# A change to a kernel

A Trainium2 kernel in Tile. Each change is traced through the code before it is run; then its result is given, and at the end why.

## The inputs

From the reference program:

~~~python
D_MODEL = 1024
BATCH = 1
SEQ = 256
DEPTH = 2
DEC_BATCH = 8
DEC_SEQ = 1
PAST_LEN = 1024
PAGE_SIZE = 128
F32 = jnp.float32
RET_HEADS = 4
RET_DK = 128
RET_DV = 128
RET_CHUNK = 128
ROPE_BASE = 10000.0
SSD_HEADS = 16
SSD_HEAD_DIM = 64
SSD_GROUPS = 2
SSD_STATE = 128
SSD_CONV = 4
SSD_CHUNK = 128
SSD_INNER = SSD_HEADS * SSD_HEAD_DIM
SSD_CONV_DIM = SSD_INNER + 2 * SSD_GROUPS * SSD_STATE
SWA_Q_HEADS = 8
SWA_KV_HEADS = 2
SWA_HEAD_DIM = 64
WINDOW = 128
SWA_QBLK = 128
N_BUCKETS = 32
BUCKET_MAX_DIST = 128
D_FF = ((8 * D_MODEL // 3 + 255) // 256) * 256
ALPHA = (2 * DEPTH) ** 0.25
BETA = (8 * DEPTH) ** -0.25
EPS = 1e-5
IN_SIZES = (RET_HEADS * RET_DK, RET_HEADS * RET_DK, RET_HEADS * RET_DV, RET_HEADS * RET_DV,
            SSD_INNER, SSD_CONV_DIM, SSD_HEADS,
            SWA_Q_HEADS * SWA_HEAD_DIM, SWA_KV_HEADS * SWA_HEAD_DIM, SWA_KV_HEADS * SWA_HEAD_DIM,
            3 * D_MODEL)
N_IN = sum(IN_SIZES)
~~~

The reference program's inputs, by name, type and shape:

~~~text
x_prompt: float32 [1, 256, 1024]
x_sample: float32 [8, 1, 1024]
state_ret: float32 [2, 8, 4, 128, 128]
state_ssm: float32 [2, 8, 16, 64, 128]
state_conv: float32 [2, 8, 3, 1536]
cache_swa_k: float32 [2, 8, 128, 2, 64]
cache_swa_v: float32 [2, 8, 128, 2, 64]
w_in: float32 [2, 1024, 8464]
conv_w: float32 [2, 4, 1536]
conv_b: float32 [2, 1536]
dt_bias: float32 [2, 16]
a_log: float32 [2, 16]
d_skip: float32 [2, 16]
ssd_norm_w: float32 [2, 1024]
sinks: float32 [2, 8]
rel_bias: float32 [32, 8]
w_br_ret: float32 [2, 512, 1024]
w_br_ssd: float32 [2, 1024, 1024]
w_br_swa: float32 [2, 512, 1024]
w_out: float32 [2, 1024, 1024]
ln1_g: float32 [2, 1024]
ln1_b: float32 [2, 1024]
ln2_g: float32 [2, 1024]
ln2_b: float32 [2, 1024]
w_ffn_gate: float32 [2, 1024, 2816]
w_ffn_up: float32 [2, 1024, 2816]
w_ffn_down: float32 [2, 2816, 1024]
~~~

## The kernel

This version passes the check below. Parts that the changes do not touch are left out, as marked.

~~~python
import math
from contextlib import ExitStack, nullcontext
import numpy as np
import concourse.bass as bass
import concourse.tile as tile
from concourse import mybir
from concourse._compat import with_exitstack
F32 = mybir.dt.float32
F32R = mybir.dt.float32r
AF = mybir.ActivationFunctionType
ALU = mybir.AluOpType
AX = mybir.AxisListType
PSUM = bass.MemoryType.PSUM
DRAM = bass.MemoryType.DRAM
D = 1024
DEPTH = 2
SEQ = 256
NS = 8
T = SEQ + NS
KB = D // 128
N_IN = 8464
D_FF = 2816
KF = D_FF // 128
ALPHA = (2 * DEPTH) ** 0.25
EPS = 1e-5
PAST = 1024
NEG = -1e30
RSCALE = 128**-0.5
CONV = 1536
QR, KR, VR, GR, ZZ, XBC, DT, QC, KC, GATE = 0, 512, 1024, 1536, 2048, 3072, 4608, 4624, 5136, 5392
def _bucket(dist):
    n, mx = 32, 128
    e = n // 2
    df = np.maximum(dist, 1).astype(np.float32)
    large = e + (np.log(df / np.float32(e)) / np.float32(math.log(mx / e)) * np.float32(n - e)).astype(np.int32)
    return np.where(dist < e, dist, np.minimum(large, n - 1))
# ... lines 37 to 42 left out
    half = 64
# ... lines 44 to 53 left out
    lg = np.log(1.0 - 2.0 ** (-5.0 - np.arange(4)))
# ... lines 55 to 83 left out
    off, cols, at = {}, [], 0
# ... lines 85 to 91 left out
_CST, _OFF = _constants()
LOG_GAMMA = [math.log(1.0 - 2.0 ** (-5.0 - h)) for h in range(4)]
class Kern:
    def __init__(self, ctx, tc, a):
        self.ctx, self.tc, self.nc, self.a = ctx, tc, tc.nc, a
        self.last, self.after = {}, ()
        E = ctx.enter_context
        self.cp = E(tc.tile_pool(name="cp", bufs=1))
        self.xp = E(tc.tile_pool(name="xp", bufs=1))
        self.wp = E(tc.tile_pool(name="wp", bufs=4))
        self.wps, self.nstrip = [self.wp], 0
        self.hp = E(tc.tile_pool(name="hp", bufs=3))
        self.gp = E(tc.tile_pool(name="gp", bufs=4))
        self.psg = E(tc.tile_pool(name="psg", bufs=4, space=PSUM))
        self.psm = E(tc.tile_pool(name="psm", bufs=4, space=PSUM))
        self.dp = E(tc.tile_pool(name="dp", bufs=2, space=DRAM))
    def mm(self, out, lhsT, rhs, start=True, stop=True):
        return self.nc.tensor.matmul(out, lhsT, rhs, start=start, stop=stop).ins
    def tr(self, out, in_):
        k = in_.shape[0]
        self.nc.tensor.transpose(out, in_, self.c("ident")[:k, :k])
    def c(self, name):
        at, n = _OFF[name]
        return self.cst[:, at : at + n]
    def act(self, out, in_, func=AF.Copy, bias=None, scale=1.0, accum=None):
        kw = {}
        if bias is not None:
            kw["bias"] = bias
        if accum is not None:
            kw["accum_out"] = accum
        i = self.nc.scalar.activation(out=out, in_=in_, func=func, scale=scale, **kw)
        self.last[func] = i.ins
        return i.ins
    def tt(self, out, a, b, op):
        return self.nc.vector.tensor_tensor(out=out, in0=a, in1=b, op=op).ins
    def mul(self, out, a, b):
        self.tt(out, a, b, ALU.mult)
    def add(self, out, a, b):
        self.tt(out, a, b, ALU.add)
    def sub(self, out, a, b):
        self.tt(out, a, b, ALU.subtract)
    def stt(self, out, a, s, b, op0, op1):
        return self.nc.vector.scalar_tensor_tensor(out=out, in0=a, scalar=s, in1=b, op0=op0, op1=op1).ins
    def ts(self, out, a, s1, op0, s2=None, op1=None):
        kw = {"op1": op1} if op1 is not None else {}
        self.nc.vector.tensor_scalar(out=out, in0=a, scalar1=s1, scalar2=s2, op0=op0, **kw)
    def dma(self, out, in_):
        return self.nc.gpsimd.dma_start(out, in_).ins
    def ld(self, out, in_):
        self.nc.sync.dma_start(out, in_)
    def pm(self, name):
        return self.psm.tile([128, 512], F32, tag="m", name=name)
    def pg(self, name):
        return self.psg.tile([128, 512], F32, tag="g", name=name)
    def strip(self, pieces, shape, name):
        pool = self.wps[self.nstrip % len(self.wps)]
        self.nstrip += 1
        t = pool.tile([128, 2048], F32, tag="w", bufs=4 if pool is self.wp else 2, name=name)
# ... lines 150 to 154 left out
        for lo, hi, ap in pieces:
# ... lines 156 to 161 left out
    def wsplit(self, raw, shape):
        n = int(np.prod(shape))
        h = self.hp.tile([128, 1024], F32R, tag="wh", name="wh")
        l = self.hp.tile([128, 1024], F32R, tag="wl", name="wl")
        spec = {2: "p (a b) -> p a b", 3: "p (a b c) -> p a b c"}[len(shape)]
        kw = dict(zip("abc", shape))
        kw.pop("abc"[len(shape) - 1])
        hv, lv = h[:, :n].rearrange(spec, **kw), l[:, :n].rearrange(spec, **kw)
        hf = h[:, :n].bitcast(F32).rearrange(spec, **kw)
        self.act(hv, raw)
        self.sub(lv, raw, hf)
        if len(shape) == 3:
            hv = h[:, :n].rearrange("p (a b) -> p a b", a=shape[0])
            lv = l[:, :n].rearrange("p (a b) -> p a b", a=shape[0])
        return hv, lv
    def mm3(self, ps, wh, wl, xh, xl, first, last):
        self.mm(ps, wh, xh, first, False)
        self.mm(ps, wh, xl, False, False)
        self.mm(ps, wl, xh, False, last)
    def xsplit(self, h, l, src):
        self.act(h, src)
        self.sub(l, src, h.bitcast(F32))
    def gemm(self, w, x, ps, first=True, last=True):
        wh, wl = w
        n = len(x)
        for k in range(n):
            self.mm3(ps, wh[:, k], wl[:, k], x[k][0], x[k][1], first and k == 0, last and k == n - 1)
    def gemm_kouter(self, ws, x, pss):
        n = len(x)
        for k in range(n):
            for (wh, wl), ps in zip(ws, pss):
                self.mm3(ps, wh[:, k], wl[:, k], x[k][0], x[k][1], k == 0, k == n - 1)
    def load_x(self):
        nc, a, cp = self.nc, self.a, self.cp
        keep = _OFF["flip"][0]
        self.cst = cp.tile([128, keep], F32, name="cst")
        nc.sync.dma_start(self.cst[:, 0:128], a["cst"][:, 0:128])
        self.xb = [self.xp.tile([128, KB, T + 2], F32R, name=f"x{c}") for c in "hl"]
# ... lines 200 to 203 left out
        nc.sync.dma_start(xt[0], a["x_prompt"][0, 0:128])
        nc.sync.dma_start(xt[1], a["x_prompt"][0, 128:256])
        nc.sync.dma_start(xs, a["x_sample"][:, 0])
        for k in range(KB):
            ps = self.pm("ps_x")
            for c in range(2):
                self.tr(ps[:, c * 128 : (c + 1) * 128], xt[c][:, k * 128 : (k + 1) * 128])
            self.tr(ps[:, SEQ:T], xs[:, k * 128 : (k + 1) * 128])
            self.xsplit(*self.x[k], ps[:, :T])
        self.eps = cp.tile([128, 2], F32, name="eps")
        self.neg = cp.tile([128, 128], F32R, name="neg")
# ... lines 215 to 217 left out
    def load_const(self):
        nc, a = self.nc, self.a
        keep = _OFF["flip"][0]
        nc.sync.dma_start(self.cst[:, 128:], a["cst"][:, 128:keep])
        self.cs0 = self.T2("cs0")[:, : _CST.shape[1] - keep]
        nc.sync.dma_start(self.cs0, a["cst"][:, keep:])
        self.par = [None] * DEPTH
    def params(self, l):
        nc, a, cp = self.nc, self.a, self.cp
        rows = self.T2("par_rows")[:100, :128]
        q = nc.sync.dma_start
        q(rows[0:48], a["conv_w"][l].rearrange("t (b c) -> (t b) c", c=128))
        q(rows[48:60], a["conv_b"][l].rearrange("(b c) -> b c", c=128))
        for n, nm in enumerate(("ln1_g", "ln1_b", "ln2_g", "ln2_b", "ssd_norm_w")):
            q(rows[60 + 8 * n : 68 + 8 * n], a[nm][l].rearrange("(b c) -> b c", c=128))
        ps = self.pm("ps_par")
        self.tr(ps[:, :100], rows)
        t = cp.tile([128, 100], F32, name=f"par{l}")
        self.act(t[:, :60], ps[:, :60], scale=0.5)
        self.act(t[:, 60:], ps[:, 60:100])
        hd = cp.tile([128, 16 + 16 + 8 + 8], F32, name=f"head{l}")
        q(hd[:, 0:16], a["dt_bias"][l].partition_broadcast(128))
        q(hd[:, 16:32], a["a_log"][l].partition_broadcast(128))
        for s in range(2):
            q(
                hd[s * 64 : s * 64 + 64, 32:40],
                a["d_skip"][l].rearrange("(h s) -> s h", s=2)[s].partition_broadcast(64),
            )
        q(hd[:, 40:48], a["sinks"][l].partition_broadcast(128))
        self.act(hd[:, 16:32], hd[:, 16:32], AF.Exp)
        self.par[l] = (t, hd)
    def bias_table(self):
        nc, a, cs0 = self.nc, self.a, self.cs0
        flip, oh, sel = cs0[:, 0:128], cs0[:32, 128:257], cs0[:8, 257:321]
        rb = self.S([32, 8], "rb")
        nc.sync.dma_start(rb, a["rel_bias"])
        yield
        row = self.T2("brow")[:8, :385]
        nc.gpsimd.memset(row[:, :383], NEG)
        nc.sync.dma_start(row[:, 383:385], a["sinks"].rearrange("l h -> h l"))
        ps = self.pm("ps_rb")
        self.mm(ps[:8, :129], rb, oh)
        nc.vector.tensor_copy(out=row[:, 127:256], in_=ps[:8, :129])
        self.bias_s = self.cp.tile([64, 131], F32, name="bias_s")
        ps = self.pm("ps_bs")
        self.mm(ps[:64, :129], sel, row[:, 127:256])
        self.mm(ps[:64, 129:131], sel, row[:, 383:385])
        self.act(self.bias_s, ps[:64, :131])
        scr = self.dp.tile([8, 383], F32, name="scr_bias")
        self.ld(scr, row[:, :383])
        self.bias = self.dp.tile([128, 8, 256], F32, name="bias")
        for _ in range(4):
            yield
        for half in range(2):
            rev = self.T4("brev")[:, :1024]
            self.ld(
                rev.rearrange("p (h j) -> p h j", h=4),
                bass.AP(tensor=scr.tensor, offset=scr.offset + half * 4 * 383, ap=[[1, 128], [383, 4], [1, 256]]),
            )
            fw = self.T4("bfw")[:, :1024]
            for n in range(2):
                ps = self.pm("ps_flip")
                self.mm(ps, flip, rev[:, n * 512 : (n + 1) * 512])
                self.act(fw[:, n * 512 : (n + 1) * 512], ps)
            self.ld(self.bias[:, half * 4 : half * 4 + 4], fw.rearrange("p (h j) -> p h j", h=4))
            yield
    def ln_start(self, l, which):
        self.lnp = self.par[l][0], 60 + 16 * which
        par, g0 = self.lnp
        gb = par[:, g0 : g0 + 16].rearrange("p (b k) -> p k b", b=2)
        h, lo = (t[:, :, T : T + 2] for t in self.xb)
        self.nc.vector.tensor_copy(out=h, in_=gb)
        self.sub(lo, gb, h.bitcast(F32))
        with self.tc.issue_after(self.last[AF.Tanh]):
            self.act(self.rs[:, 0:1], self.eps[:, 0:1], AF.Sqrt)
    def residual(self, m, ps, final=False):
        z, (h, lo) = self.z, self.x[m]
        par, g0 = self.lnp
        self.stt(z[m], h.bitcast(F32), ALPHA, ps, ALU.mult, ALU.add)
        self.stt(z[m], lo.bitcast(F32), ALPHA, z[m], ALU.mult, ALU.add)
        if m == 0:
            self.z0 = self.gp.tile([128, T], F32R, tag="z0", bufs=1, name="z0")
            self.act(self.z0, z[0])
            pc = self.pm("ps_c")
            self.shift(pc[:, :T], True)
            self.add(z[0], z[0], pc[:, :T])
            self.pvar = self.pm("ps_var")
        elif m == 1:
            self.s1 = self.gp.tile([128, T], F32, tag="s1", bufs=1, name="s1")
            self.add(self.s1, z[0], z[1])
        else:
            self.add(self.s1, self.s1, z[m])
        sq = self.gp.tile([128, T], F32, tag="t", name="sq")
        self.act(sq, z[m], AF.Square)
        self.mm(self.pvar[:, :T], self.c("ones"), sq, m == 0, m == KB - 1)
        if not final:
            g = par[:, g0 + m : g0 + m + 1]
            self.act(h, z[m], AF.Copy, scale=g)
            self.stt(lo, z[m], g, h.bitcast(F32), ALU.mult, ALU.subtract)
    def shift(self, ps, first=False):
        self.mm(ps, self.neg, self.z0, first, True)
    def ln_stats(self):
        gp = self.gp
        ps = self.pm("ps_mu")
        self.mu_mm = self.mm(ps[:, :T], self.c("ones"), self.s1)
        nmu = self.nmu = gp.tile([128, T], F32, tag="s1", bufs=1, name="nmu")
        r = self.rstd = gp.tile([128, T], F32, tag="z0", bufs=1, name="rstd")
        v = self.pvar[:, :T]
        self.act(r, ps[:, :T], AF.Square, scale=1.0 / D)
        self.act(nmu, ps[:, :T], scale=-1.0 / D)
        self.stt(v, v, 1.0 / D, r, ALU.mult, ALU.subtract)
        self.rsqrt(r, v, 1.0, 0)
        with self.tc.issue_after(self.last[AF.Sqrt]):
            self.act(self.rs[:, 0:1], self.eps[:, 0:1], AF.Tanh)
    def ln_finish(self, final=False):
        par, g0 = self.lnp
        for k in range(KB):
            z, (h, lo) = self.z[k], self.x[k]
            b = par[:, g0 + 8 + k : g0 + 9 + k]
            self.add(z, z, self.nmu)
            self.stt(z, z, par[:, g0 + k : g0 + k + 1], self.rstd, ALU.mult, ALU.mult)
            if final:
                self.act(z, z, AF.Identity, bias=b)
            else:
                i = self.act(h, z, AF.Identity, bias=b)
                j = self.stt(lo, z, b, h.bitcast(F32), ALU.add, ALU.subtract)
                self.normed = i, j
    def unnormed(self, w, after=True):
        ps = self.pg("ps_z")
        with self.tc.issue_after(self.mu_mm) if after else nullcontext():
            self.gemm(w, self.xw, ps[:, : T + 2])
        wc = self.gp.tile([128, 2], F32, tag="wc", bufs=4, name="wc")
        v = self.gp.tile([128, T], F32, tag="t", name="v")
        self.act(wc, ps[:, T : T + 2])
        self.stt(v, self.nmu, wc[:, 0:1], ps[:, :T], ALU.mult, ALU.add)
        self.mul(v, v, self.rstd)
        self.act(v, v, AF.Identity, bias=wc[:, 1:2])
        return v
    def rsqrt(self, out, v, scale, eps):
        self.act(out, v, AF.Sqrt, bias=self.eps[:, eps : eps + 1], scale=scale)
        self.nc.vector.reciprocal(out=out, in_=out)
    def pump(self, n):
        while n > 0 and self.queue:
            g = self.queue[0]
            try:
                with ExitStack() as es:
                    for i in self.after:
                        es.enter_context(self.tc.issue_after(i))
                    next(g)
            except StopIteration:
                self.queue.pop(0)
            n -= 1
    def drain(self, g):
        while g in self.queue:
            self.pump(1)
    def layer(self, l):
        a, tc = self.a, self.tc
        self.rs = self.gp.tile([128, 8], F32, tag="rs", bufs=1, name="rs")
        self.queue = []
        with ExitStack() as es:
            self.mx = es.enter_context(tc.tile_pool(name=f"mx_{l}", bufs=1, reuse_waits="tile"))
            self.st = self.mx
            self.mixers(l)
        with ExitStack() as es:
            self.fp = es.enter_context(tc.tile_pool(name=f"fp_{l}", bufs=1, reuse_waits="tile"))
            self.st = self.fp
            self.wps, self.nstrip = [self.wp, self.wp, self.fp], 0
            self.ffn(l)
            self.wps = [self.wp]
            if l == DEPTH - 1:
                self.output()
    def slot(self, tag, cols, bufs, name, dt=F32):
        return self.mx.tile([128, cols], dt, tag=tag, bufs=bufs, name=name)
    def E8(self, name):
        return self.xp.tile([128, 8 * T], F32, tag="e8", bufs=2, name=name)
    def E4(self, name):
        return self.slot("e4", 4 * T, 3, name)
    def E2(self, name):
        return self.slot("e2", 2 * T, 1, name)
    def E1(self, name):
        return self.slot("e1", T, 4, name)
    def T8(self, name, dt=F32):
        return self.slot("t8", 8 * T, 3, name, dt)
    def T4(self, name):
        return self.slot("t4", 4 * T, 3, name)
    def T2(self, name):
        return self.slot("t2", 2 * T, 6, name)
    def T1(self, name):
        return self.slot("t1", T, 4, name)
    def ST(self, name):
        return self.slot("stg", 512, 2, name)
    def SI(self, name):
        return self.st.tile([128, 4 * T], F32, tag="in", bufs=2, name=name)
    def SO(self, name):
        return self.st.tile([128, 4 * T], F32, tag="out", bufs=2, name=name)
    def S(self, shape, name, tag=None):
        return self.mx.tile(shape, F32, tag=tag or name, bufs=1, name=name)
    def win(self, l, c0, n):
        return self.a["w_in"][l][:, c0 : c0 + n].rearrange("(k p) c -> p k c", p=128)
    def mixers(self, l):
# ... lines 418 to 420 left out
        def unit(raw, u):
            w = self.wsplit(ucol(raw, u), (8, 128))
            ps = self.pg("ps_u")
            self.gemm(w, self.x, ps[:, :T])
            return ps
        def units(c0, n, name, done, kouter=False, unnormed=False):
            for i in range(0, n, 2):
                raw = self.strip([(0, 128, self.win(l, c0 + i * 128, 256))], (8, 256), name)
# ... lines 429 to 449 left out
        for i in range(2):
# ... lines 451 to 455 left out
            if l == 0 and i == 1:
                self.load_const()
                self.params(0)
                self.queue.append(self.bias_table())
            for u in range(2):
                t = 2 * i + u
                w = self.wsplit(raw[:, :, :, u * 64 : (u + 1) * 64], (8, 2, 64))
# ... lines 463 to 479 left out
        wd = self.hp.tile([128, 1024], F32R, tag="wh", name="wd")
# ... lines 481 to 485 left out
        ps = self.pg("ps_dt")
# ... lines 487 to 502 left out
        half = lambda w, s: w[:, :, s * 512 : s * 512 + 512]
# ... lines 504 to 509 left out
        def gate_y(m, ps):
            zt = self.E1("zt")
            self.silu2(zt, ps[:, :T])
            xm = xs[:, m * T : (m + 1) * T]
            self.mul(xm, xm, zt)
# ... lines 515 to 535 left out
        for s in range(4):
            raw = self.strip([(0, 128, wo[:, :, s * 256 : s * 256 + 256])], (8, 256), "w_o")
            for u in range(2):
# ... lines 539 to 541 left out
                self.gemm(w, mx, ps[:, :T], last=m == 0)
                if m:
                    self.shift(ps[:, :T])
                self.residual(m, ps[:, :T])
        if l + 1 < DEPTH:
            self.params(l + 1)
        self.ln_stats()
    def branch(self, l, gi, kk, load, gen, hl):
# ... lines 550 to 554 left out
        for s in range(2):
            ths = []
            for i in range(2):
                graw = self.strip([(0, 128, self.win(l, GATE + gi * 1024 + (2 * s + i) * 256, 256))], (8, 256), "w_gate")
                for u in range(2):
# ... lines 560 to 562 left out
                    th = self.gp.tile([128, T], F32, tag="th", bufs=5, name="th")
# ... lines 564 to 570 left out
            for u in range(0, 4, per):
# ... lines 572 to 577 left out
                for v in range(per):
# ... lines 579 to 584 left out
                    else:
                        t = self.gp.tile([128, T], F32, tag="t", name="brt")
# ... lines 587 to 589 left out
    def silu2(self, out, ps):
        th = self.gp.tile([128, T], F32, tag="t", name="th2")
        self.act(th, ps, AF.Tanh, scale=0.5)
        self.stt(out, th, 1.0, ps, ALU.add, ALU.mult)
    def rope(self, out, ps):
        sw, t = self.E1("sw"), self.E1("rt")
        self.act(sw[0:64], ps[64:128, :T])
        self.act(sw[64:128], ps[0:64, :T])
        self.mul(t, ps[:, :T], self.c("cos"))
        self.mul(sw, sw, self.c("sin"))
        self.add(out, t, sw)
    def conv_prep(self, l):
        a, par = self.a, self.par[l][0]
        st = self.T8("cst_rows")[:24, :CONV]
        self.ld(st, a["state_conv"][l].rearrange("b t c -> (b t) c"))
        ps = self.pm("ps_conv")
# ... lines 606 to 619 left out
    def conv(self, l, m, ps, out):
        par = self.par[l][0]
        acc, th = self.E1("cacc"), self.E1("cth")
        self.act(acc, ps[:, :T], AF.Identity, bias=par[:, 48 + m : 49 + m], scale=par[:, 36 + m : 37 + m])
        self.act(self.craw[:, :, m], ps[:, 253:256])
        self.act(self.craws[:, :, m], ps[:, 256:264])
        for s in range(1, 4):
            w = par[:, (3 - s) * 12 + m : (3 - s) * 12 + m + 1]
            self.stt(acc[:, s:256], ps[:, 0 : 256 - s], w, acc[:, s:256], ALU.mult, ALU.add)
        self.add(acc[:, 256:264], acc[:, 256:264], self.spre[:, m])
        self.act(th, acc, AF.Tanh)
        self.stt(out, th, 1.0, acc, ALU.add, ALU.mult)
    def ssd(self, l, dtf):
        nc, a = self.nc, self.a
        par, hd = self.par[l]
        xs, bc = self.xs, self.bc
        xs3 = xs.rearrange("p (m t) -> p m t", m=8)
        B = lambda g: bc[:, g * T : (g + 1) * T]
        C = lambda g: bc[:, (2 + g) * T : (3 + g) * T]
        ps = self.pm("ps_craw")
# ... lines 640 to 649 left out
        ps = self.pm("ps_dt")
# ... lines 651 to 659 left out
        self.act(e, e, AF.Exp, scale=-1.0)
        self.ts(s, e, 2.0, ALU.add)
        nc.vector.reciprocal(out=s, in_=s)
# ... lines 663 to 677 left out
        ps = self.pm("ps_cs")
# ... lines 679 to 689 left out
        ps = self.pm("ps_cst")
        self.tr(ps[:32, :128], cs[:, :32])
        cst = self.S([32, 128], "cst_t", "so")
        self.act(cst, ps[:32, :128])
        scr = self.dp.tile([32, 128], F32, tag="scr_cs", name="scr_cs")
# ... lines 695 to 698 left out
        ps = self.pm("ps_pk")
# ... lines 700 to 708 left out
        dd = self.dd = self.gp.tile([128, 2, 8, NS], F32, tag="dd", bufs=1, name="dd")
        self.act(dd.rearrange("p a b c -> p (a b c)"), ps2[:, :128])
        xd = self.xd = self.gp.tile([128, 8, NS], F32, tag="xd", bufs=1, name="xd")
        self.mul(xd, xs3[:, :, SEQ:T], dd[:, 0])
        yield
        ps = self.pm("ps_bct")
# ... lines 715 to 718 left out
        scb = self.scb = self.dp.tile([NS, 512], F32, tag="scr_bc", name="scr_bc")
# ... lines 720 to 723 left out
        ps = self.pm("ps_cbs")
# ... lines 725 to 727 left out
        ps = self.pm("ps_bt")
# ... lines 729 to 772 left out
        def load_state(b):
            s0, bb = self.SI("s0")[:, :1024], self.T1("cb")[:, :256]
            self.ld(
                s0.rearrange("p (m n) -> p m n", m=8),
                a["state_ssm"][l, b].rearrange("(m two) p n -> (two p) m n", two=2),
            )
            self.ld(bb, scb[b, 256:512].partition_broadcast(128))
            loaded.append((s0, bb))
# ... lines 781 to 838 left out
        nc, par, xs = self.nc, self.par[l][0], self.xs
# ... lines 840 to 863 left out
    def swa(self, l):
# ... lines 865 to 870 left out
        ps = self.pm("ps_ct")
# ... lines 872 to 875 left out
        ps = self.pm("ps_cts")
# ... lines 877 to 880 left out
        for src, dst, new, o in ((256, "o_k_p", "o_k_s", 0), (128, "o_v_p", "o_v_s", 128)):
# ... lines 882 to 886 left out
        cl = h4[:, 4 * T :].rearrange("p (t n) -> p t n", t=4)
        self.chl = [(ch[:, t], cl[:, t]) for t in range(4)]
        pos = [self.pm("ps_po0"), self.pm("ps_po1")]
        for half in range(2):
            P = slice(half * 64, half * 64 + 64)
            lg = self.T8("lg")[:, :1536]
            bias = self.T4("bias_t")[:, :1024].rearrange("p (h j) -> p h j", h=4)
            self.ld(bias, self.bias[:, half * 4 : half * 4 + 4])
            for t in range(4):
                h = half * 4 + t
                ps = self.pm("ps_sc")
                self.mm(ps[:, 0:128], qc3[P, t, 0:128], kT[P, 0:128])
                self.mm(ps[:, 128:384], qc3[P, t, 128:256], kT[P, 0:256])
                o = t * 384
                self.stt(lg[:, o : o + 128], ps[:, :128], 0.125, bias[:, t, 128:256], ALU.mult, ALU.add)
                self.stt(lg[:, o + 128 : o + 384], ps[:, 128:384], 0.125, bias[:, t], ALU.mult, ALU.add)
                if t % 2:
                    yield
            mx = self.S([128, 4, 3], f"mx{half}")
            nm = self.S([128, 4, 2], f"nm{half}")
            den = self.S([128, 4, 3], f"den{half}")
            es = self.S([128, 4, 2], f"es{half}")
            sk = sinks[:, half * 4 : half * 4 + 4]
            nc.vector.tensor_reduce(
# ... lines 911 to 918 left out
            for t in range(4):
                o = t * 384
                self.act(lg[:, o : o + 128], lg[:, o : o + 128], AF.Exp, bias=nm[:, t, 0:1], accum=den[:, t, 0:1])
                self.act(lg[:, o + 128 : o + 384], lg[:, o + 128 : o + 384], AF.Exp, bias=nm[:, t, 1:2], accum=den[:, t, 1:2])
            self.add(den[:, :, 0:2], den[:, :, 0:2], es)
            nc.vector.reciprocal(out=den[:, :, 0:2], in_=den[:, :, 0:2])
            nc.vector.tensor_copy(out=den[:, :, 2], in_=den[:, :, 1])
            yield
            lg3 = lg.rearrange("p (c j) -> p c j", j=128)
            self.mul(lg3, lg3, den.rearrange("p t c -> p (t c)").unsqueeze(2).to_broadcast([128, 12, 128]))
            pT = []
            for c in range(3):
                pT.append(self.T2("pT")[:, :512])
# ... lines 932 to 961 left out
        for half in range(2):
            P = slice(half * 64, half * 64 + 64)
# ... lines 964 to 966 left out
        ps = self.pm("ps_ss")
        for b in range(NS):
            self.mm(ps[:64, :129], qv[:, b * 64 : b * 64 + 64], KT3[:, b], b == 0, b == NS - 1)
        lg = self.S([64, 129], "lgs", "lgs")
        self.stt(lg, ps[:64, :129], 0.125, self.bias_s[:, :129], ALU.mult, ALU.add)
        st = self.S([64, 4], "sst")
# ... lines 973 to 978 left out
        self.act(lg, lg, AF.Exp, bias=st[:, 0:1], accum=st[:, 2:3])
        self.add(st[:, 2:3], st[:, 2:3], st[:, 1:2])
        nc.vector.reciprocal(out=st[:, 2:3], in_=st[:, 2:3])
        self.ts(lg, lg, st[:, 2:3], ALU.mult)
        yield
        ps = self.pm("ps_pp")
# ... lines 985 to 995 left out
        ps = self.pm("ps_so")
# ... lines 997 to 1001 left out
        ps = self.pm("ps_sot")
        self.tr(ps[:, :64], so)
        yield
        for half in range(2):
            P = slice(half * 64, half * 64 + 64)
# ... lines 1007 to 1010 left out
    def ret(self, l):
# ... lines 1012 to 1028 left out
        ps = self.pm("ps_vs")
# ... lines 1030 to 1033 left out
        scv = self.scv = self.dp.tile([NS, 512], F32, tag="scr_v", name="scr_v")
        self.ld(scv, vs)
        ps = self.pm("ps_rs")
# ... lines 1037 to 1041 left out
        st = self.ST("rst")
# ... lines 1043 to 1046 left out
        def load_state(h):
            s0 = self.SI("rs0")[:, :1024]
            self.ld(s0.rearrange("p (b v) -> p b v", b=8), a["state_ret"][l][:, h].rearrange("b k v -> k b v"))
            loaded.append(s0)
# ... lines 1051 to 1081 left out
        for i, src in enumerate((qk3[:, 0:4], qk3[:, 4:8], v3)):
            nc.vector.tensor_copy(out=cols[:, i].rearrange("p (h b) -> p h b", h=4), in_=src[:, :, SEQ:T])
        self.ks = self.gp.tile([128, 32], F32, tag="ks", bufs=1, name="ks")
        nc.vector.tensor_copy(out=self.ks, in_=cols[:, 1])
        ps = self.pm("ps_qkv")
# ... lines 1087 to 1099 left out
        bs, mv = self.S([128, 9, 6], "rbs"), self.S([128, 9, 2], "rmv")
# ... lines 1101 to 1108 left out
        rr = self.S([128, 9], "rrr")
        self.rsqrt(rr, mv[:, :, 1], 4.0, 1)
        yield
        ons = self.S([32, 128], "ons", "so")
        on = self.T4("on")
        for c in range(2):
            for h in range(4):
                i = c * 4 + h
                self.ts(
                    on[:, i * 128 : (i + 1) * 128],
                    po[c][:, h * 128 : (h + 1) * 128],
                    mv[:, i, 0:1],
                    ALU.subtract,
                    rr[:, i : i + 1],
                    ALU.mult,
                )
        self.ts(ons, os, mv[:32, 8, 0:1], ALU.subtract, rr[:32, 8:9], ALU.mult)
        yield
# ... lines 1127 to 1132 left out
        ps = self.pm("ps_rts")
# ... lines 1134 to 1141 left out
        yield
    def caches(self, l, after):
        a = self.a
        with self.tc.issue_after(after):
            self.dma(a["o_conv_s"][l][:, 0:2], a["state_conv"][l][:, 1:3])
            for src, dst in (("cache_swa_k", "o_k_s"), ("cache_swa_v", "o_v_s")):
                self.dma(a[dst][l][:, 0:127], a[src][l][:, 1:128])
    def ssm_update(self, l):
        a, dd, xd = self.a, self.dd, self.xd
        def load(b):
            s0, bb = self.SI("s0")[:, :1024], self.fp.tile([128, 256], F32, tag="bb", bufs=2, name="bb")
            self.ld(
                s0.rearrange("p (m n) -> p m n", m=8),
                a["state_ssm"][l, b].rearrange("(m two) p n -> (two p) m n", two=2),
            )
            self.ld(bb, self.scb[b, 0:256].partition_broadcast(128))
            return s0, bb
        nxt = load(0)
        for b in range(NS):
# ... lines 1161 to 1164 left out
            for m in range(8):
                q = slice(m * 128, (m + 1) * 128)
                self.act(sd[:, q], s0[:, q], AF.Copy, scale=dd[:, 1, m, b : b + 1])
                self.stt(sd[:, q], bb[:, (m // 4) * 128 : (m // 4) * 128 + 128], xd[:, m, b : b + 1], sd[:, q], ALU.mult, ALU.add)
            last = self.dma(
                a["o_ssm_s"][l, b].rearrange("(m two) p n -> (two p) m n", two=2),
                sd.rearrange("p (m n) -> p m n", m=8),
            )
            yield
        self.caches(l, last)
    def ret_update(self, l):
        a, scv = self.a, self.scv
        def load(h):
            s0 = self.SI("rs0")[:, :1024]
            vb = self.fp.tile([128, 1024], F32, tag="vb", bufs=1, name="vb")
            self.ld(s0.rearrange("p (b v) -> p b v", b=8), a["state_ret"][l][:, h].rearrange("b k v -> k b v"))
            self.ld(
                vb.rearrange("p (b v) -> p b v", b=8),
                bass.AP(tensor=scv.tensor, offset=scv.offset + h * 128, ap=[[0, 128], [512, 8], [1, 128]]),
            )
            return s0, vb
        for h in range(4):
# ... lines 1187 to 1189 left out
            for b in range(NS):
                q = slice(b * 128, (b + 1) * 128)
                self.stt(sn[:, q], vb[:, q], self.ks[:, h * 8 + b : h * 8 + b + 1], sn[:, q], ALU.mult, ALU.add)
            self.dma(a["o_ret_s"][l][:, h].rearrange("b k v -> k b v"), sn.rearrange("p (b v) -> p b v", b=8))
            yield
    def ffn(self, l):
        a, gp = self.a, self.gp
        wg = a["w_ffn_gate"][l].rearrange("(k p) c -> p k c", p=128)
        wu = a["w_ffn_up"][l].rearrange("(k p) c -> p k c", p=128)
        hh = [self.fp.tile([128, T], F32R, name=f"fh{l}_{f}") for f in range(KF)]
        hl = [self.fp.tile([128, T], F32R, name=f"fl{l}_{f}") for f in range(KF)]
        self.queue.append(self.ssm_update(l))
        self.queue.append(self.ret_update(l))
        for s in range(0, KF, 2):
            cs = slice(s * 128, (s + 2) * 128)
            rg = self.strip([(0, 128, wg[:, :, cs])], (8, 256), "w_fg")
            ru = self.strip([(0, 128, wu[:, :, cs])], (8, 256), "w_fu")
            for u in range(2):
                f = s + u
                uc = slice(u * 128, (u + 1) * 128)
                w1, w2 = self.wsplit(rg[:, :, uc], (8, 128)), self.wsplit(ru[:, :, uc], (8, 128))
                if f < 3:
                    pg, pu = self.unnormed(w1, f > 0), self.unnormed(w2)
                    if f == 2:
                        self.ln_finish()
                        self.after = self.normed
                else:
                    pg, pu = self.pg("ps_fg"), self.pg("ps_fu")
                    self.gemm(w1, self.x, pg[:, :T])
                    self.gemm(w2, self.x, pu[:, :T])
                t = self.fp.tile([128, T], F32, tag="ft", bufs=4, name="ft")
                self.act(t, pg[:, :T], AF.Tanh, scale=0.5)
                self.stt(t, t, 1.0, pg[:, :T], ALU.add, ALU.mult)
                self.mul(t, t, pu[:, :T])
                i = self.act(hh[f], t, scale=0.5)
                j = self.stt(hl[f], t, 0.5, hh[f].bitcast(F32), ALU.mult, ALU.subtract)
                if f >= 2:
                    self.after = i, j
                if f >= 2:
                    self.pump(1)
        self.pump(1000)
        self.after = ()
        self.ln_start(l, 1)
        zt = self.E8("z2")
        self.z = [zt[:, m * T : (m + 1) * T] for m in range(KB)]
        wd = a["w_ffn_down"][l].rearrange("(k p) c -> p k c", p=128)
        x = list(zip(hh, hl))
        for s in range(2):
            pss = [(self.pm if s == 0 else self.pg)("ps_fd") for _ in range(4)]
            for k0, kk in ((0, 8), (8, 8), (16, 6)):
                for i in range(2):
                    c0 = s * 512 + i * 256
                    raw = self.strip([(0, 128, wd[:, k0 : k0 + kk, c0 : c0 + 256])], (kk, 256), "w_fd")
                    for v in range(2):
                        u = 2 * i + v
                        w = self.wsplit(raw[:, :, v * 128 : (v + 1) * 128], (kk, 128))
                        m = 4 * s + u
                        self.gemm(w, x[k0 : k0 + kk], pss[u][:, :T], k0 == 0, k0 == 16 and m == 0)
                        if k0 == 16:
                            if m:
                                self.shift(pss[u][:, :T])
                            self.residual(m, pss[u][:, :T], l == DEPTH - 1)
        self.ln_stats()
        if l == DEPTH - 1:
            self.ln_finish(final=True)
    def output(self):
        a = self.a
        yt = [self.SO(f"yt{c}")[:, :D] for c in range(2)] + [self.SI("yts")[:, :D]]
        for s in range(2):
            for c in range(3):
                ps = self.pm("ps_y")
                n = 128 if c < 2 else NS
                for k in range(4):
                    self.tr(ps[:n, k * 128 : (k + 1) * 128], self.z[4 * s + k][:, c * 128 : c * 128 + n])
                dst = yt[c][:n, s * 512 : (s + 1) * 512]
                if c % 2:
                    self.act(dst, ps[:n])
                else:
                    self.nc.vector.tensor_copy(out=dst, in_=ps[:n])
                o = a["o_y_p"][0, c * 128 : (c + 1) * 128] if c < 2 else a["o_y_s"][:, 0]
                self.nc.sync.dma_start(o[:, s * 512 : (s + 1) * 512], dst)
@with_exitstack
def hybrid_trunk(ctx: ExitStack, tc: tile.TileContext, a):
    k = Kern(ctx, tc, a)
    for l in range(DEPTH):
        k.layer(l)
_INS = [
# ... lines 1277 to 1281 left out
_OUTS = [
# ... lines 1283 to 1288 left out
def kernel(**inputs):
# ... lines 1290 to 1298 left out
    for name, v in given.items():
        v = _np.ascontiguousarray(v)
        arrays[f"in_{name}_dram"] = v
        args[name] = nc.dram_tensor(f"in_{name}_dram", v.shape, _mybir.dt.from_np(v.dtype), kind="ExternalInput").ap()
    for i, (name, shape) in enumerate(_OUTS):
        args[name] = nc.dram_tensor(f"out_{i}_dram", shape, _mybir.dt.float32, kind="ExternalOutput").ap()
# ... lines 1305 to 1309 left out
~~~

## The check

Each version is built for the chip and then run in the instruction-level simulator with its race detector on. The run must end, and the outputs must be finite and agree with the reference within bounds. A version can fail by a data race, a semaphore race, a deadlock, NaN or inf, wrong values, a read of memory that it has not written, or a refusal by the build. The simulator fills memory that was never written with NaN and refuses most reads of bytes that still belong to an earlier tile. Tile gives a tile its slot at its first write; tiles of one tag take their slots in the order in which the code first writes them, while other ready work may be reordered; a deadlock over slots is found when the kernel is built. The race detector takes semaphore waits and drains, with what follows from them, as order. Queue order serves between TensorE's matmuls and transposes, except in the row-tile case below; on another engine it does not order a compute instruction's write after an earlier compute instruction's read, whatever the distance. It also counts as data races, when nothing orders them, two engines on one PSUM bank and 32-partition quadrant, reads included; two matmuls from different row tiles of one tiling mode into one bank and quadrant; and two Pool instructions in which different Q7 cores both read or both write the same 16 partitions, the cores being counted from each operand's start partition. A wait on an engine's compute instruction covers its earlier compute instructions. Most reads of SBUF or PSUM bytes last written under another tensor's name are refused, padding included.

## Change 1, to the kernel above

~~~diff
--- before.py
+++ after.py
@@ -204,7 +204,12 @@
         nc.sync.dma_start(xt[0], a["x_prompt"][0, 0:128])
         nc.sync.dma_start(xt[1], a["x_prompt"][0, 128:256])
         nc.sync.dma_start(xs, a["x_sample"][:, 0])
+        bias = self.bias_table()
+        next(bias)
+        self.queue.append(bias)
         for k in range(KB):
+            if k == KB - 1:
+                self.pump(1)
             ps = self.pm("ps_x")
             for c in range(2):
                 self.tr(ps[:, c * 128 : (c + 1) * 128], xt[c][:, k * 128 : (k + 1) * 128])
@@ -219,8 +224,6 @@
         nc, a = self.nc, self.a
         keep = _OFF["flip"][0]
         nc.sync.dma_start(self.cst[:, 128:], a["cst"][:, 128:keep])
-        self.cs0 = self.T2("cs0")[:, : _CST.shape[1] - keep]
-        nc.sync.dma_start(self.cs0, a["cst"][:, keep:])
         self.par = [None] * DEPTH
     def params(self, l):
         nc, a, cp = self.nc, self.a, self.cp
@@ -247,14 +250,17 @@
         self.act(hd[:, 16:32], hd[:, 16:32], AF.Exp)
         self.par[l] = (t, hd)
     def bias_table(self):
-        nc, a, cs0 = self.nc, self.a, self.cs0
+        nc, a = self.nc, self.a
+        keep = _OFF["flip"][0]
+        cs0 = self.T2("cs0")[:, : _CST.shape[1] - keep]
+        nc.sync.dma_start(cs0, a["cst"][:, keep:])
         flip, oh, sel = cs0[:, 0:128], cs0[:32, 128:257], cs0[:8, 257:321]
         rb = self.S([32, 8], "rb")
         nc.sync.dma_start(rb, a["rel_bias"])
-        yield
         row = self.T2("brow")[:8, :385]
         nc.gpsimd.memset(row[:, :383], NEG)
         nc.sync.dma_start(row[:, 383:385], a["sinks"].rearrange("l h -> h l"))
+        yield
         ps = self.pm("ps_rb")
         self.mm(ps[:8, :129], rb, oh)
         nc.vector.tensor_copy(out=row[:, 127:256], in_=ps[:8, :129])
@@ -266,7 +272,7 @@
         scr = self.dp.tile([8, 383], F32, name="scr_bias")
         self.ld(scr, row[:, :383])
         self.bias = self.dp.tile([128, 8, 256], F32, name="bias")
-        for _ in range(4):
+        for _ in range(6):
             yield
         for half in range(2):
             rev = self.T4("brev")[:, :1024]
@@ -290,7 +296,7 @@
         self.sub(lo, gb, h.bitcast(F32))
         with self.tc.issue_after(self.last[AF.Tanh]):
             self.act(self.rs[:, 0:1], self.eps[:, 0:1], AF.Sqrt)
-    def residual(self, m, ps, final=False):
+    def residual(self, m, ps, sums, final=False):
         z, (h, lo) = self.z, self.x[m]
         par, g0 = self.lnp
         self.stt(z[m], h.bitcast(F32), ALPHA, ps, ALU.mult, ALU.add)
@@ -301,23 +307,35 @@
             pc = self.pm("ps_c")
             self.shift(pc[:, :T], True)
             self.add(z[0], z[0], pc[:, :T])
-            self.pvar = self.pm("ps_var")
         elif m == 1:
             self.s1 = self.gp.tile([128, T], F32, tag="s1", bufs=1, name="s1")
             self.add(self.s1, z[0], z[1])
         else:
             self.add(self.s1, self.s1, z[m])
-        sq = self.gp.tile([128, T], F32, tag="t", name="sq")
-        self.act(sq, z[m], AF.Square)
-        self.mm(self.pvar[:, :T], self.c("ones"), sq, m == 0, m == KB - 1)
-        if not final:
-            g = par[:, g0 + m : g0 + m + 1]
+        if sums is not None:
+            sq = sums if m == 0 else self.gp.tile([128, T], F32, tag="t", name="sq")
+            self.act(sq, z[m], AF.Square)
+            if m:
+                self.add(sums, sums, sq)
+        else:
+            if m == 0:
+                self.pvar = self.pm("ps_var")
+            sq = self.gp.tile([128, T], F32, tag="t", name="sq")
+            self.act(sq, z[m], AF.Square)
+            self.mm(self.pvar[:, :T], self.c("ones"), sq, m == 0, m == KB - 1)
+        g = par[:, g0 + m : g0 + m + 1]
+        if final:
+            self.act(h.bitcast(F32), z[m], AF.Copy, scale=g)
+        else:
             self.act(h, z[m], AF.Copy, scale=g)
             self.stt(lo, z[m], g, h.bitcast(F32), ALU.mult, ALU.subtract)
     def shift(self, ps, first=False):
         self.mm(ps, self.neg, self.z0, first, True)
-    def ln_stats(self):
+    def ln_stats(self, sums=None):
         gp = self.gp
+        if sums is not None:
+            self.pvar = self.pm("ps_var")
+            self.mm(self.pvar[:, :T], self.c("ones"), sums)
         ps = self.pm("ps_mu")
         self.mu_mm = self.mm(ps[:, :T], self.c("ones"), self.s1)
         nmu = self.nmu = gp.tile([128, T], F32, tag="s1", bufs=1, name="nmu")
@@ -329,19 +347,16 @@
         self.rsqrt(r, v, 1.0, 0)
         with self.tc.issue_after(self.last[AF.Sqrt]):
             self.act(self.rs[:, 0:1], self.eps[:, 0:1], AF.Tanh)
-    def ln_finish(self, final=False):
+    def ln_finish(self):
         par, g0 = self.lnp
         for k in range(KB):
             z, (h, lo) = self.z[k], self.x[k]
             b = par[:, g0 + 8 + k : g0 + 9 + k]
             self.add(z, z, self.nmu)
             self.stt(z, z, par[:, g0 + k : g0 + k + 1], self.rstd, ALU.mult, ALU.mult)
-            if final:
-                self.act(z, z, AF.Identity, bias=b)
-            else:
-                i = self.act(h, z, AF.Identity, bias=b)
-                j = self.stt(lo, z, b, h.bitcast(F32), ALU.add, ALU.subtract)
-                self.normed = i, j
+            i = self.act(h, z, AF.Identity, bias=b)
+            j = self.stt(lo, z, b, h.bitcast(F32), ALU.add, ALU.subtract)
+        self.normed = i, j
     def unnormed(self, w, after=True):
         ps = self.pg("ps_z")
         with self.tc.issue_after(self.mu_mm) if after else nullcontext():
@@ -384,8 +399,6 @@
             self.wps, self.nstrip = [self.wp, self.wp, self.fp], 0
             self.ffn(l)
             self.wps = [self.wp]
-            if l == DEPTH - 1:
-                self.output()
     def slot(self, tag, cols, bufs, name, dt=F32):
         return self.mx.tile([128, cols], dt, tag=tag, bufs=bufs, name=name)
     def E8(self, name):
@@ -456,7 +469,6 @@
             if l == 0 and i == 1:
                 self.load_const()
                 self.params(0)
-                self.queue.append(self.bias_table())
             for u in range(2):
                 t = 2 * i + u
                 w = self.wsplit(raw[:, :, :, u * 64 : (u + 1) * 64], (8, 2, 64))
@@ -542,7 +554,7 @@
                 self.gemm(w, mx, ps[:, :T], last=m == 0)
                 if m:
                     self.shift(ps[:, :T])
-                self.residual(m, ps[:, :T])
+                self.residual(m, ps[:, :T], None)
         if l + 1 < DEPTH:
             self.params(l + 1)
         self.ln_stats()
@@ -887,13 +899,14 @@
         cl = h4[:, 4 * T :].rearrange("p (t n) -> p t n", t=4)
         self.chl = [(ch[:, t], cl[:, t]) for t in range(4)]
         pos = [self.pm("ps_po0"), self.pm("ps_po1")]
+        lgs, dens = [], []
         for half in range(2):
             P = slice(half * 64, half * 64 + 64)
             lg = self.T8("lg")[:, :1536]
+            lgs.append(lg)
             bias = self.T4("bias_t")[:, :1024].rearrange("p (h j) -> p h j", h=4)
             self.ld(bias, self.bias[:, half * 4 : half * 4 + 4])
             for t in range(4):
-                h = half * 4 + t
                 ps = self.pm("ps_sc")
                 self.mm(ps[:, 0:128], qc3[P, t, 0:128], kT[P, 0:128])
                 self.mm(ps[:, 128:384], qc3[P, t, 128:256], kT[P, 0:256])
@@ -902,9 +915,12 @@
                 self.stt(lg[:, o + 128 : o + 384], ps[:, 128:384], 0.125, bias[:, t], ALU.mult, ALU.add)
                 if t % 2:
                     yield
+        for half in range(2):
+            lg = lgs[half]
             mx = self.S([128, 4, 3], f"mx{half}")
             nm = self.S([128, 4, 2], f"nm{half}")
-            den = self.S([128, 4, 3], f"den{half}")
+            den = self.S([128, 4, 2], f"den{half}")
+            dens.append(den)
             es = self.S([128, 4, 2], f"es{half}")
             sk = sinks[:, half * 4 : half * 4 + 4]
             nc.vector.tensor_reduce(
@@ -920,12 +936,14 @@
                 o = t * 384
                 self.act(lg[:, o : o + 128], lg[:, o : o + 128], AF.Exp, bias=nm[:, t, 0:1], accum=den[:, t, 0:1])
                 self.act(lg[:, o + 128 : o + 384], lg[:, o + 128 : o + 384], AF.Exp, bias=nm[:, t, 1:2], accum=den[:, t, 1:2])
-            self.add(den[:, :, 0:2], den[:, :, 0:2], es)
-            nc.vector.reciprocal(out=den[:, :, 0:2], in_=den[:, :, 0:2])
-            nc.vector.tensor_copy(out=den[:, :, 2], in_=den[:, :, 1])
-            yield
-            lg3 = lg.rearrange("p (c j) -> p c j", j=128)
-            self.mul(lg3, lg3, den.rearrange("p t c -> p (t c)").unsqueeze(2).to_broadcast([128, 12, 128]))
+            self.add(den, den, es)
+            nc.vector.reciprocal(out=den, in_=den)
+            yield
+            P = slice(half * 64, half * 64 + 64)
+            lq = lg.rearrange("p (t j) -> p t j", t=4)
+            self.mul(lq[:, :, 0:128], lq[:, :, 0:128], den[:, :, 0:1].to_broadcast([128, 4, 128]))
+            self.mul(lq[:, :, 128:384], lq[:, :, 128:384], den[:, :, 1:2].to_broadcast([128, 4, 256]))
+            yield
             pT = []
             for c in range(3):
                 pT.append(self.T2("pT")[:, :512])
@@ -1110,17 +1128,17 @@
         self.rsqrt(rr, mv[:, :, 1], 4.0, 1)
         yield
         ons = self.S([32, 128], "ons", "so")
-        on = self.T4("on")
+        on, nb = self.T4("on"), self.S([128, 9], "nb")
+        self.stt(nb, mv[:, :, 0], -1.0, rr, ALU.mult, ALU.mult)
         for c in range(2):
             for h in range(4):
                 i = c * 4 + h
-                self.ts(
+                self.act(
                     on[:, i * 128 : (i + 1) * 128],
                     po[c][:, h * 128 : (h + 1) * 128],
-                    mv[:, i, 0:1],
-                    ALU.subtract,
-                    rr[:, i : i + 1],
-                    ALU.mult,
+                    AF.Identity,
+                    bias=nb[:, i : i + 1],
+                    scale=rr[:, i : i + 1],
                 )
         self.ts(ons, os, mv[:32, 8, 0:1], ALU.subtract, rr[:32, 8:9], ALU.mult)
         yield
@@ -1166,6 +1184,8 @@
                 q = slice(m * 128, (m + 1) * 128)
                 self.act(sd[:, q], s0[:, q], AF.Copy, scale=dd[:, 1, m, b : b + 1])
                 self.stt(sd[:, q], bb[:, (m // 4) * 128 : (m // 4) * 128 + 128], xd[:, m, b : b + 1], sd[:, q], ALU.mult, ALU.add)
+                if m == 3:
+                    yield
             last = self.dma(
                 a["o_ssm_s"][l, b].rearrange("(m two) p n -> (two p) m n", two=2),
                 sd.rearrange("p (m n) -> p m n", m=8),
@@ -1190,6 +1210,8 @@
             for b in range(NS):
                 q = slice(b * 128, (b + 1) * 128)
                 self.stt(sn[:, q], vb[:, q], self.ks[:, h * 8 + b : h * 8 + b + 1], sn[:, q], ALU.mult, ALU.add)
+                if b == 3:
+                    yield
             self.dma(a["o_ret_s"][l][:, h].rearrange("b k v -> k b v"), sn.rearrange("p (b v) -> p b v", b=8))
             yield
     def ffn(self, l):
@@ -1227,9 +1249,13 @@
                     self.after = i, j
                 if f >= 2:
                     self.pump(1)
-        self.pump(1000)
-        self.after = ()
         self.ln_start(l, 1)
+        final = l == DEPTH - 1
+        sums = self.fp.tile([128, T], F32, name="sums")
+        if final:
+            gr, br = self.fp.tile([128, 1024], F32, tag="vb", bufs=1, name="gr"), self.SI("br")[:, :D]
+            self.ld(gr, a["ln2_g"][l].partition_broadcast(128))
+            self.ld(br, a["ln2_b"][l].partition_broadcast(128))
         zt = self.E8("z2")
         self.z = [zt[:, m * T : (m + 1) * T] for m in range(KB)]
         wd = a["w_ffn_down"][l].rearrange("(k p) c -> p k c", p=128)
@@ -1245,29 +1271,50 @@
                         w = self.wsplit(raw[:, :, v * 128 : (v + 1) * 128], (kk, 128))
                         m = 4 * s + u
                         self.gemm(w, x[k0 : k0 + kk], pss[u][:, :T], k0 == 0, k0 == 16 and m == 0)
+                        self.pump(1)
                         if k0 == 16:
                             if m:
                                 self.shift(pss[u][:, :T])
-                            self.residual(m, pss[u][:, :T], l == DEPTH - 1)
-        self.ln_stats()
-        if l == DEPTH - 1:
-            self.ln_finish(final=True)
-    def output(self):
-        a = self.a
-        yt = [self.SO(f"yt{c}")[:, :D] for c in range(2)] + [self.SI("yts")[:, :D]]
-        for s in range(2):
-            for c in range(3):
-                ps = self.pm("ps_y")
-                n = 128 if c < 2 else NS
-                for k in range(4):
-                    self.tr(ps[:n, k * 128 : (k + 1) * 128], self.z[4 * s + k][:, c * 128 : c * 128 + n])
-                dst = yt[c][:n, s * 512 : (s + 1) * 512]
-                if c % 2:
-                    self.act(dst, ps[:n])
-                else:
-                    self.nc.vector.tensor_copy(out=dst, in_=ps[:n])
-                o = a["o_y_p"][0, c * 128 : (c + 1) * 128] if c < 2 else a["o_y_s"][:, 0]
-                self.nc.sync.dma_start(o[:, s * 512 : (s + 1) * 512], dst)
+                            self.residual(m, pss[u][:, :T], sums, final)
+                            if final:
+                                self.turn(m)
+        assert not self.queue
+        self.after = ()
+        if final:
+            self.output(sums, gr, br)
+        else:
+            self.ln_stats(sums)
+    CHUNKS = (0, 128, T - 128)
+    def turn(self, m):
+        if m in (0, 6):
+            self.pt = [(self.pm if m == 0 else self.pg)("ps_y") for _ in range(3)]
+            self.pts = self.pts + [self.pt] if m else [self.pt]
+        if m in (4, 5):
+            return
+        for k in (4, 5, 6) if m == 6 else (m,):
+            for c, t0 in enumerate(self.CHUNKS):
+                self.tr(self.pt[c][:, (k % 4) * 128 : (k % 4 + 1) * 128], self.x[k][0].bitcast(F32)[:, t0 : t0 + 128])
+    def output(self, sums, gr, br):
+        a, nc = self.a, self.nc
+        ps = self.pm("ps_st")
+        for i, src in enumerate((self.s1, sums)):
+            for c, t0 in enumerate(self.CHUNKS):
+                self.mm(ps[:, 3 * i + c : 3 * i + c + 1], src[:, t0 : t0 + 128], self.c("ones")[:, 0:1])
+        st = self.fp.tile([128, 4, 3], F32, name="stat")
+        mu, m2, r, q = (st[:, i] for i in range(4))
+        self.ts(mu, ps[:, 0:3], -1.0 / D, ALU.mult)
+        self.mul(m2, mu, mu)
+        self.stt(r, ps[:, 3:6], 1.0 / D, m2, ALU.mult, ALU.subtract)
+        self.rsqrt(r, r, 1.0, 0)
+        self.mul(q, mu, r)
+        y = [self.SO("yt0")[:, :D], self.SO("yt1")[:, :D], self.SI("yts")[:, :D]]
+        for c, (o, lo) in enumerate(((a["o_y_p"][0, 0:128], 0), (a["o_y_p"][0, 128:256], 0), (a["o_y_s"][:, 0], 120))):
+            P = slice(lo // 32 * 32, 128)
+            for s in range(2):
+                f = slice(s * 512, (s + 1) * 512)
+                self.stt(y[c][P, f], gr[P, f], q[P, c : c + 1], br[P, f], ALU.mult, ALU.add)
+                self.stt(y[c][P, f], self.pts[s][c][P], r[P, c : c + 1], y[c][P, f], ALU.mult, ALU.add)
+                nc.sync.dma_start(o[:, f], y[c][lo:128, f])
 @with_exitstack
 def hybrid_trunk(ctx: ExitStack, tc: tile.TileContext, a):
     k = Kern(ctx, tc, a)
~~~

### Trace

1. Hunks in order.
- `load_x`: creates and steps `bias_table`, queues it, and pumps once at k=7.
- `load_const`: drops the `cs0` load.
- `bias_table`: takes over the `cs0` load (tag t2), yields later, and has six idle yields.
- `residual`: `sums` accumulates squares on the Vector engine. The final case writes `h.bitcast(F32)` with g*z.
- `ln_stats(sums)`: one ones-matmul into `pvar`. `ln_finish` loses its final branch.
- `layer`: the `output` call goes. `mixers`: the queue append goes, and `residual` gets None.
- `swa`: scores of both halves come first, `den` becomes [128,4,2], and two broadcast multiplies replace one.
- `ret`: `nb` and a biased, scaled activation.
- `ssm_update`, `ret_update`: an extra yield at m==3 and b==3.
- `ffn`: `pump(1000)` goes, `sums` (fp) is new, `gr` takes tag "vb" with bufs=1, `br` takes tag "in". A pump follows each down gemm, and `turn` is called.
- `turn`, `output`: PSUM tiles in psm and psg, `stat`, three y tiles.

2. Bias table start. Who writes `cs0` before `self.mm(ps[:8, :129], rb, oh)`? The generator's own `nc.sync.dma_start(cs0, a["cst"][:, keep:])`, run by `next(bias)`. `rb` and `row` are also filled before the first yield. The step at k=7 takes `ps_rb` and `ps_bs` in psm, each evacuated at once. Closed.

3. Residual, non-final. `sums` is written by the Square at m=0 and then added to at m=1..7. `ln_stats(sums)` multiplies by ones with start=True, giving the same sum as eight accumulating matmuls. `self.normed = i, j` after the loop holds the last pair, as before. Closed.

4. Attention. Both `lg` tiles (t8, three slots) are now live together. Whether a third and a fourth t8 tile are live at once depends on partly omitted lines of `swa`, `branch` and `ssd`. The multiplies are exact: column block 0 by `den[:, :, 0:1]`, blocks 1 and 2 by `den[:, :, 1:2]`, which is what the copied third column did. No finding from printed lines.

5. Retention norm. (x - mean)*r equals x*r + (-mean*r). `nb` is written by `self.stt(nb, mv[:, :, 0], -1.0, rr, ALU.mult, ALU.mult)`. The ScalarE page of the Trainium skill gives func(scale*in+bias) with per-partition operands, and ScalarE may read PSUM. What fills `mv[32:, 8]` is omitted.

6. PSUM at layer 1, s=0. The four `ps_fd` tiles fill psm. At m=0, `ps_c` takes bank 0 after the `stt` that reads pss[0]. `turn(0)` then wants three tiles while pss[1..3] live. Does that lock? pt[0] follows `ps_c`. pt[1] waits for pss[1], whose remaining matmuls write an already placed tile and need no new psm slot, so they can run ahead. pt[2] likewise waits for pss[2]. After m=3 one bank is free, which serves `ps_st`. In s=1, `turn(6)` needs three psg slots, and residuals 4, 5 and 6 have released three. Closed.

7. Output arithmetic. `CHUNKS` = 0, 128, 136. Tokens 256..263 fall on rows 120..127 of chunk 2. P = 96..128 starts on a quadrant, and the store takes 120:128, eight rows. k%4 fills blocks 0..3 in both sets. `ps_st` gets six one-column start=True matmuls, none accumulating. mu is -mean, q is -mean*rstd, so y = g*q + b + g*z*r. Correct.

8. Pump count. The question is whether the updates are finished where `pump(1000)` stood. The gate/up loop has f=0..21, with a pump for f>=2: 20 pumps. `ssm_update` printed yields are 8*2 = 16, plus the step that runs `caches` and ends: 17. `ret_update` has 4*2 = 8 yields plus one: 9. The total is 26, so six steps remain. Before, the total was 9+5 = 14, and all were done. After 20 pumps `ret_update` has had three steps: h=0 first half, h=0 second half, h=1 first half. The 24 down pumps cover the six, so `assert not self.queue` holds.

9. Tag "vb". At this point layer 1 executes `gr ... self.fp.tile([128, 1024], F32, tag="vb", bufs=1, name="gr")` and loads it. First-write order in the tag is vb(0), vb(1), gr, then vb(2), vb(3). Could a hidden prefetch alter this? The call sites of `load` in `ret_update` are omitted, but even one load ahead would put vb(2) before gr and leave vb(3) after it. So a later vb needs gr's only slot, and gr is live until `self.stt(y[c][P, f], gr[P, f], ...)` for c=2 in `output`.

10. Does the output in turn need the retention update? Its y tiles are two `SO` tiles (tag "out", bufs=2) and one `SI` (tag "in", bufs=2), all first written after the pumped updates. The `sn` tile for h=2 is placed before them and cannot be released until `self.stt(sn[:, q], vb[:, q], ...)` and its DMA have run. The line placing `sn` is omitted. If it is "out", sn(2) and sn(3) hold both slots, or precede yt0 in the order. Then yt0 waits for sn, sn waits for vb, vb waits for gr, and gr waits for the reads that write yt0, a closed ring. If it shares "in" with s0, `br` holds one slot until `output` and s0(2) the other until sn(2) is written from it, so sn(2) gets none, `yts` waits behind it and a ring closes too. With a hidden prefetch the ring would have to run through vb(3), and only one "out" slot may be held by sn(3); yt0 could take the other and yt1 follow it there, so it need not close.

11. Can reordering break the ring? Tiles of one tag keep code order for first writes, so vb(2) cannot overtake gr and yt0 cannot overtake sn. No engine choice changes this. Layer 0 has `final` false and no gr, so it is unaffected.

12. Weighing. Everything else printed closes, with t8 pressure in `swa` unseen. The ring over "vb" and the staging tags does not depend on timing and would be met when slots are placed at build. The remaining doubt is the hidden tag of `sn`, though both natural choices lock. The forecast is a deadlock over slots in layer 1.

Verdict before the run: it deadlocks (chance of passing: 5 in 100).

### Result

The version deadlocked.

~~~text
DeadlockException: Deadlock detected!
Tile vb_13144 (needed by I-13146, InstDMACopy from kernel.py::141) is waiting for a slot of tag 'vb' (without tag= or offset=, a tile's tag is its name) of pool 'fp_1' (bufs=1); all of that tag's slots are held by gr_13071.
Tile yt0_13877 (needed by I-13880, InstTensorScalarPtr from kernel.py::134) is waiting for a slot of tag 'out' of pool 'fp_1' (bufs=2); all of that tag's slots are held by rsn_13147, rsn_13220.
If the tiles on a line above must be live at the same time, raise bufs= for their tag or give some of them another tag.
  line 1352, in kernel: with _tile.TileContext(nc, schedule_with_timeline_sim=True) as tc:
~~~

## Trying a fix

Steps 9 and 10 found it: vb_13144 waits on gr_13071, yt0_13877 on rsn_13147 and rsn_13220, so `sn` likely takes "out". The repair writes `gr` after the last vb; at s == 1, twelve down pumps have covered the six remaining steps, with no added space.

~~~diff
--- before.py
+++ after.py
@@ -1253,8 +1253,4 @@
         final = l == DEPTH - 1
         sums = self.fp.tile([128, T], F32, name="sums")
-        if final:
-            gr, br = self.fp.tile([128, 1024], F32, tag="vb", bufs=1, name="gr"), self.SI("br")[:, :D]
-            self.ld(gr, a["ln2_g"][l].partition_broadcast(128))
-            self.ld(br, a["ln2_b"][l].partition_broadcast(128))
         zt = self.E8("z2")
         self.z = [zt[:, m * T : (m + 1) * T] for m in range(KB)]
@@ -1263,4 +1259,8 @@
         for s in range(2):
             pss = [(self.pm if s == 0 else self.pg)("ps_fd") for _ in range(4)]
+            if final and s == 1:
+                gr, br = self.fp.tile([128, 1024], F32, tag="vb", bufs=1, name="gr"), self.SI("br")[:, :D]
+                self.ld(gr, a["ln2_g"][l].partition_broadcast(128))
+                self.ld(br, a["ln2_b"][l].partition_broadcast(128))
             for k0, kk in ((0, 8), (8, 8), (16, 6)):
                 for i in range(2):
~~~

All vb, rs0 and rsn tiles are now first written before gr, br, yt0, yt1 and yts, so each staging slot is released without waiting for `output`. The two "in" slots then serve br and yts. Tags and sizes stay unchanged. What remains is a fault that the deadlock hid, in the PSUM turns, the attention reordering or the final statistics; the printed lines show none, but several neighbours are left out. Chance of passing: 82 in 100.

The patched version was refused by the build.

~~~text
DOES NOT COMPILE: [INTERNAL_ERROR] [NCC_INLA001] Unhandled exception with message: === BIR verification failed ===
Reason: Instruction output is consumed by FP32r matmult I-176 but is not rounded to FP32r
Instruction: I-13375
Opcode: Activation
Instruction Source: (Activation: I-13375)Source Kernel "kernel:"File "kernel.py",line 122
Output index: 0
Argument AP:
Access Pattern: [[2128,128],[1,264]]
Offset: 0
Memory Location: {xh_84}@SB<0,28320>(128x8512)#Internal DebugInfo: <xh_84||[128, 8, 266]>
[cut]
~~~

### A second try, on top of the first

The first fault is gone: no slot deadlock is reported, and a refusal that it hid now shows. The message, cut at its end, names Activation I-13375 writing xh_84 at offset 0 over 264 columns, with a row of 2128 = 8 * 266. That is `self.x[0]`'s high half, so the writer is `self.act(h.bitcast(F32), z[m], AF.Copy, scale=g)` at m = 0 of the final residual. FP32r matmul I-176 reads the same tensor, and the build asks that its writers round, however late they come. All eight m share the slip. Writing `h` itself would round the output. The product needs a plain F32 tile that `turn` reads; `z[m]` in place would spoil `self.s1` at m = 1. Tag "t" of `gp` adds no space.

~~~diff
--- before.py
+++ after.py
@@ -326,5 +326,7 @@
         g = par[:, g0 + m : g0 + m + 1]
         if final:
-            self.act(h.bitcast(F32), z[m], AF.Copy, scale=g)
+            gz = self.gp.tile([128, T], F32, tag="t", name="gz")
+            self.act(gz, z[m], AF.Copy, scale=g)
+            self.gz = self.gz + [gz] if m else [gz]
         else:
             self.act(h, z[m], AF.Copy, scale=g)
@@ -1294,5 +1296,5 @@
         for k in (4, 5, 6) if m == 6 else (m,):
             for c, t0 in enumerate(self.CHUNKS):
-                self.tr(self.pt[c][:, (k % 4) * 128 : (k % 4 + 1) * 128], self.x[k][0].bitcast(F32)[:, t0 : t0 + 128])
+                self.tr(self.pt[c][:, (k % 4) * 128 : (k % 4 + 1) * 128], self.gz[k][:, t0 : t0 + 128])
     def output(self, sums, gr, br):
         a, nc = self.a, self.nc
~~~

No unrounded write then reaches xh_84, and the transposes read full F32 values. The new risk is the four slots of tag "t". Before `turn(6)`, gz of m = 4, 5 and 6 hold three, leaving one for a square; at the start, gz of m = 0, 1 and 2 do the same until the PSUM tiles free, which needs no "t" tile. So no ring closes. Races or wrong values may still be hidden. Chance of passing: 77 in 100.

The patched version passed the check.

The pass confirms that the two patches together clear the slot ring and the refusal; the patched version was not run on a chip. Both patches cure, for the check. They give up the earlier load of `gr` and `br` and the reuse of `h` as scratch. That load now rests on twelve down pumps covering six steps, with no assert before it. The first try's "the printed lines show none" was false: the write through `h.bitcast(F32)` was printed. Its tag for `sn` was read from the message, since the line that places `sn` is left out.

## Why change 1 failed

The first fault is a matter of slots. Tiles of one tag are first written in code order, by the check's stated terms, so a new tile of a one-slot tag holds up every later tile of that tag until its last reader has run. Before the change, the 20 pumps of the gate/up loop covered all 14 steps, so the queue was empty before `self.ln_start(l, 1)` even without `self.pump(1000)`, and there was no `gr`.

The second fault is a matter of types, and the deadlock hid it. By the build's message, an Activation whose output an FP32r matmul consumes has to round it to FP32r. Viewing the output as F32 takes the rounding away, while the tensor stays the one that earlier matmuls read. Before the change `if not final` kept the last residual from writing `h` at all, and `output` transposed the plain F32 tiles of `self.z`.

On a chip. The build stops while the instructions are being ordered, so no program exists and nothing reaches a chip.

The trace in hindsight. The forecast was right by the cause of the first message. Steps 8 and 9 decided it, and step 10 closed the ring. Step 10 rested on left-out lines for the tag of `sn`; the message shows "out". Its case with `sn` in "in", and the hidden prefetch of steps 9 and 10, were guesses; ids 13144, 13146 and 13147 suggest that the load directly precedes its `sn`.

The trace missed the second fault. Step 1 names the write of `h.bitcast(F32)`, but step 3 treats only the non-final residual and step 7 ends with "Correct" after the arithmetic alone. So "Everything else printed closes" in step 12 is false. The patched version's pass settles the slot doubt of step 4, and the PSUM count of step 6 agrees with it.

To carry over. When a generator's remaining steps are deferred past a new tile in one of its tags, count steps against pumps. Then check whether any reader of the new tile waits for a slot that the leftover steps hold. When a tensor that FP32r matmuls read is reused as scratch, check that each new writer still rounds, or give the value a plain F32 tile.
